# A change to a kernel

A Trainium2 kernel in raw Bass. Each change is traced through the code before it is run; then its result is given, and at the end why.

## The inputs

From the reference program:

~~~python
D_MODEL = 1024
BATCH = 1
SEQ = 512
DEPTH = 2
CTX_LEN = 256
GRID_W = 64
Q_BLOCK = 128
ROPE_THETA = 10000.0
EPS = 1e-6
F_GROUPS = 4
F_GROUP_DIM = 128
F_WIDTH = F_GROUPS * F_GROUP_DIM
MLA_HEADS = 8
MLA_Q_RANK = 256
MLA_KV_RANK = 256
MLA_NOPE_DIM = 64
MLA_ROPE_DIM = 32
MLA_QK_DIM = MLA_NOPE_DIM + MLA_ROPE_DIM
MLA_V_DIM = 64
MLA_WIDTH = MLA_HEADS * MLA_V_DIM
GQA_HEADS = 8
GQA_KV_HEADS = 2
GQA_GROUP = GQA_HEADS // GQA_KV_HEADS
GQA_HEAD_DIM = 64
GQA_WIDTH = GQA_HEADS * GQA_HEAD_DIM
GQA_KV_WIDTH = GQA_KV_HEADS * GQA_HEAD_DIM
N_BRANCHES = 3
D_FF = 4 * D_MODEL
N_MOD = 6
KV_COLS = MLA_KV_RANK + MLA_ROPE_DIM + 2 * GQA_KV_WIDTH
KV_SPLITS = (MLA_KV_RANK, MLA_KV_RANK + MLA_ROPE_DIM, MLA_KV_RANK + MLA_ROPE_DIM + GQA_KV_WIDTH)
REST_SPLITS = (F_WIDTH, F_WIDTH + MLA_Q_RANK, F_WIDTH + MLA_Q_RANK + GQA_WIDTH)
IN_COLS = KV_COLS + F_WIDTH + MLA_Q_RANK + GQA_WIDTH + N_BRANCHES * D_MODEL
HEAD_DIM = 64
N_A_LAYERS = DEPTH // 2
MEM_HEADS = 4
def setup_inputs(seed=0):
    out = dict(first_inputs(seed))
    for name, value in second_inputs(seed + 1).items():
        if name != "x":
            out[name + "_2"] = value
    return out
def setup_inputs(seed=0):
    import zlib
    import numpy as np
    out = dict(_drawn_inputs(seed))
    spreads = {}
    factors = {'ctx': 7.273,
     'b_ada': 4.072,
     'b_gate': 8.0,
     'mla_q_g': 8.0,
     'mla_kv_g': 8.0,
     'w_uq': 6.29,
     'w_uk': 6.879,
     'gqa_q_g': 8.0,
     'gqa_k_g': 8.0,
     'a_norm_2': 3.991,
     'a_q_norm_2': 8.0,
     'a_k_norm_2': 7.757,
     'a_lambda_q1_2': 3.689,
     'a_subln_2': 7.095,
     'kv_norm_2': 8.0,
     'b_norm_2': 8.0,
     'mem_norm_2': 8.0,
     'mem_q_norm_2': 8.0,
     'mem_k_norm_2': 8.0}
    for name, (base, spread) in spreads.items():
        noise = np.random.default_rng([zlib.crc32(name.encode()), seed]).standard_normal(out[name].shape)
        drawn = base * np.exp(spread * noise) if base else spread * noise
        out[name] = __import__('jax').numpy.asarray(drawn.astype(out[name].dtype))
    for name, factor in factors.items():
        out[name] = (out[name] * factor).astype(out[name].dtype)
    return out
~~~

## The kernel

This version passes the check below. Parts that the changes do not touch are left out, as marked.

~~~python
from collections import namedtuple
from contextlib import ExitStack, contextmanager
import itertools
from math import sqrt
import numpy as np
import concourse.bass as bass
from concourse import mybir
F32 = mybir.dt.float32
F32R = mybir.dt.float32r
I32 = mybir.dt.int32
ALU = mybir.AluOpType
ACT = mybir.ActivationFunctionType
AX_X = mybir.AxisListType.X
ds = bass.ds
P = 128
D = 1024
KD = D // P
S, M = 512, 256
T = S + M
XT, CT, NT = S // P, M // P, T // P
DEPTH = 2
EPS = 1e-6
H = 8
NOPE, ROT, QK = 64, 32, 96
HD = 64
KVH = 2
KV_COLS = 256 + ROT + 2 * KVH * HD
F_COL = KV_COLS
CQ_COL = F_COL + 512
QG_COL = CQ_COL + 256
GATE_COL = QG_COL + 512
REST = GATE_COL - KV_COLS
KR_COL, KG_COL, VG_COL = 256, 256 + ROT, 256 + ROT + KVH * HD
# ... lines 34 to 52 left out
        self.sem, self.n = sem, 0
class Chain:
    def __init__(self, sem):
        self.sem, self.base, self.k = sem, 0, 0
    def link(self, eng, ins):
        self.k += 1
        ins.then_inc(self.sem, 1)
        eng.wait_ge(self.sem, self.base + self.k)
# ... lines 61 to 73 left out
def bc(ap, axis, n):
    v = ap.unsqueeze(axis)
    shape = list(v.shape)
    shape[axis] = n
    return v.to_broadcast(shape)
def build(nc, A, out):
    ctx = ExitStack()
    with ctx:
        def sb(name, *shape, dt=F32):
            return ctx.enter_context(nc.sbuf_tensor(name, [P, *shape], dt))
        places = {}
# ... lines 85 to 89 left out
        def signal(name):
            return Signal(ctx.enter_context(nc.semaphore(name)))
        @contextmanager
        def block(join=True):
            yield Lanes(nc)
            if join:
                nc.all_engine_barrier()
        X = placed("X", NT, D)
        HT = placed("HT", KD, T)
        ring = [placed(f"ring{s}", SLOT) for s in range(SLOTS)]
        U = placed("U", 34128)
        ident = sb("ident", P)
        rope = sb("rope", XT, 96)
# ... lines 103 to 105 left out
        grow = sb("grow", 2, HD)
# ... lines 107 to 109 left out
        def view(at, *shape):
            n = int(np.prod(shape))
            v = U[:, at:at + n]
            if len(shape) == 2:
                return v.rearrange("p (a b) -> p a b", b=shape[1])
            if len(shape) == 3:
                return v.rearrange("p (a b c) -> p a b c", b=shape[1], c=shape[2])
            return v
        P1 = view(0, NT, GATE_COL)
        O = view(0, NT, D)
# ... lines 120 to 126 stand in the diff
        at_att = at_ft + 8 * T
        ATT = 30144 - at_att
        GB_ROWS = view(at_ft, 2, D)
        G_ROWS = view(at_ft + 2 * D, 2, D)
        at_xn = at_ft + 4 * D
        XN = view(at_xn, D)
        XN_SPARE = view(at_ft, D)
        ps = ctx.enter_context(nc.psum_tensor("ps", [P, 8, 512], F32))
# ... lines 135 to 140 left out
        mm_done = signal("mm_done")
        evac_done = signal("evac_done")
        act_done = signal("act_done")
        dve_done = signal("dve_done")
# ... lines 145 to 147 left out
        xn_ready = signal("xn_ready")
# ... lines 149 to 159 left out
        dft_loaded = signal("dft_loaded")
# ... lines 161 to 179 left out
        x_stored = signal("x_stored")
# ... lines 181 to 196 left out
        j_split = signal("j_split")
        v_rounded = signal("v_rounded")
        v_split = signal("v_split")
        o_taken = signal("o_taken")
# ... lines 201 to 206 stand in the diff
        p_cast = signal("p_cast")
        mac_loaded = [signal(f"mac_loaded{i}") for i in range(2)]
        mac_freed = signal("mac_freed")
        mac_summed = signal("mac_summed")
# ... lines 211 to 217 left out
        dve_chain = Chain(ctx.enter_context(nc.semaphore("dve_chain")))
# ... lines 219 to 224 left out
        def slot(s, k, n, at=0):
            return ring[s][:, at:at + k * n].rearrange("p (k n) -> p k n", n=n)
        def columns(w, k, width, base=0):
# ... lines 228 to 232 left out
        def split_operand(src, hi, lo, n):
            with block() as b:
                @b.scalar
                def _(act):
                    for k in range(KD):
                        act.activation(hi[:, k, 0:n], src[:, k, 0:n], ACT.Copy).then_inc(act_done.sem, 1)
                @b.vector
                def _(dve):
                    for k in range(KD):
                        dve.wait_ge(act_done.sem, act_done.n + k + 1)
                        last = dve.tensor_tensor(lo[:, k, 0:n], src[:, k, 0:n], hi[:, k, 0:n].bitcast(F32), ALU.subtract)
                    dve_chain.link(dve, last)
# ... lines 245 to 257 left out
        def gemm(G, mms, evac, depth, split=None, join=True, ready=None, loads=None, macs=None, behind=None, between=None, pieced=None, given=False, beside=None, middle=None):
            n, parts, issue = streams[at_stream[0]]
            at_stream[0] += 1
            with block(join) as b:
# ... lines 262 to 310 left out
                if split:
                    name, cols, hi, pieces, *more = split
                    scale = more[0] if more else (None, None)
# ... lines 314 to 377 left out
                    sp.dma_start(rope[:, :, :], A["rope"].rearrange("(t p) c -> p t c", p=P)).then_inc(loaded.sem, 16)
                @b.scalar
                def _(act):
                    cc = stat[:, 0:16].rearrange("p (k c) -> p k c", c=2)
                    with nc.allow_non_contiguous_dma("columns of the conditionings"):
                        act.dma_start(cc[:, :, 0:1], A["c"].rearrange("a (k p) -> p k a", p=P)).then_inc(c_loaded.sem, 16)
                        act.dma_start(cc[:, :, 1:2], A["c_ctx"].rearrange("(k p a) -> p k a", p=P, a=1)).then_inc(c_loaded.sem, 16)
                    act.wait_ge(c_loaded.sem, 32)
                    act.activation(stat[:, 16:32], stat[:, 0:16], ACT.Silu).then_inc(sil_ready.sem, 1)
                @b.gpsimd
                def _(pool):
                    for sg in credited:
                        pool.sem_inc(sg.sem, CREDIT)
                @b.vector
                def _(dve):
                    dve.memset(cst[:, 0:1], EPS)
                    dve.memset(cst[:, 1:2], 1.0)
                    for i in range(2):
                        for j in range(2):
                            dve.memset(pick[:, i, j:j + 1], 1.0 if i == j else 0.0)
# ... lines 398 to 403 left out
                def _(pe):
                    pe.wait_ge(bias_loaded.sem, 48)
                    for l in range(DEPTH):
                        last = pe.transpose(ps[:, 7, l * 6 * KD:(l + 1) * 6 * KD], BIAS[0:6 * KD, l, :],
                                            ident[0:6 * KD, 0:6 * KD])
                    last.then_inc(bias_turned.sem, 1)
                @b.vector
                def _(dve):
                    dve.wait_ge(bias_turned.sem, 1)
                    turned = ps[:, 7, 0:DEPTH * 6 * KD].rearrange("p (l j) -> p l j", l=DEPTH)
                    for c in range(2):
                        for part in range(6):
                            js = slice(part * KD, (part + 1) * KD)
                            last = dve.tensor_scalar(modc[:, :, js, c], turned[:, :, js], float(part % 3 == 1), None, ALU.add)
                    dve_chain.link(dve, last)
# ... lines 419 to 439 left out
                def _(dve):
                    dve.wait_ge(mod_turned.sem, 1)
                    m = modc[:, 0, 0:2 * KD, :]
                    dve.tensor_tensor(m, m, ps[:, 7, 0:4 * KD].rearrange("p (a b) -> p a b", b=2),
                                      ALU.add).then_inc(mod_ready.sem, 1)
# ... lines 445 to 566 left out
        ROOT = stat[:, 240:336]
        def inverse_root(dve, v, n):
            r, half = ROOT[:, 0:n], stat[:, 336:336 + n]
            dve_chain.link(dve, dve.reciprocal(r, r))
            dve_chain.link(dve, dve.tensor_tensor(half, r, r, ALU.mult))
            dve_chain.link(dve, dve.tensor_tensor(half, half, v, ALU.mult))
            dve_chain.link(dve, dve.tensor_scalar(half, half, -0.5, 1.5, ALU.mult, ALU.add))
            dve_chain.link(dve, dve.tensor_tensor(v, r, half, ALU.mult))
# ... lines 575 to 607 left out
        def turn_tile(pe, p, n, xn, bank, warm=0):
# ... lines 609 to 628 left out
        def place_in_halves(act, p, l, part, t, bank):
# ... lines 630 to 632 left out
            for half in range(2):
                ks = range(half * KD // 2, (half + 1) * KD // 2)
                for k in ks:
                    last = act.activation(HT[:, k, tokens], ps[:, bank + k // 4, k % 4 * P:(k % 4 + 1) * P], ACT.Identity,
                                          scale=modc[:, l, (part + 1) * KD + k, who:who + 1],
# ... lines 638 to 657 left out
        def gain_tile(act, p, n, t, bank):
            tokens = slice(t * P, (t + 1) * P)
            act.wait_ge(turn_done.sem, p.turned + n + 1)
            for k in range(KD):
                last = act.activation(HT[:, k, tokens], ps[:, bank + k // 4, k % 4 * P:(k % 4 + 1) * P], ACT.Identity,
                                      scale=gains[:, int(t >= XT), k:k + 1])
# ... lines 664 to 676 left out
        def first_ht():
            p = tile_pass(NT, NT)
            ada_biases()
            with block(False) as b:
# ... lines 681 to 691 left out
                def _(act):
# ... lines 693 to 696 left out
                    for t in range(NT):
# ... lines 698 to 700 left out
                        if t == 4:
                            act.wait_ge(ring_full[0].sem, 16)
                            for q in range(4):
                                act.activation(PROJECT_W[0][:, first_piece(q)], ring[0][:, first_piece(q)],
                                               ACT.Copy).then_inc(w_rounded[0].sem, 1)
                    copied(3)
                @b.gpsimd
                def _(pool):
                    for q in range(4):
                        pool.wait_ge(w_rounded[0].sem, q + 1)
                        pool.tensor_tensor(LO[0][:, first_piece(q)], ring[0][:, first_piece(q)],
                                           PROJECT_W[0][:, first_piece(q)].bitcast(F32), ALU.subtract).then_inc(w_split[0].sem, 1)
# ... lines 713 to 716 left out
                def _(sp):
                    store_hi(sp, p)
                @b.scalar
                def _(act):
                    act.wait_ge(mod_ready.sem, 1)
                    for t in range(NT):
                        place_tile(act, p, 0, 0, t, 2 * (t % 2), HALF)
                        act.wait_ge(half_placed.sem, t + 1)
                        round_tile(act, p, t)
                @b.gpsimd
                def _(pool):
                    for t in range(NT):
                        rest_tile(pool, p, t)
# ... lines 730 to 741 left out
        def half_beside(p):
            def halves(dve, u):
                if u == 0:
                    for t in range(NT):
                        place_half(dve, p, t)
# ... lines 747 to 753 stand in the diff
                                                                           *weight_parts(s, PROJECT_W, width, k, 0, width))])]
            def evac(b, n):
                @b.scalar
                def _(act):
                    def body(i):
# ... lines 759 to 857 stand in the diff
            dve_chain.link(dve, dve.tensor_reduce(sums, v, AX_X, ALU.add))
            dve_chain.link(dve, dve.tensor_scalar(sums, sums, 1.0 / width, EPS, ALU.mult, ALU.add))
        def turn(dve, src, first, second, cos, sin, tmps, done=None):
            a, c, d, e = tmps
            dve.tensor_tensor(a, first, cos, ALU.mult)
# ... lines 863 to 871 left out
        def tmp4(*shape, places=None):
            n = int(np.prod(shape))
            out = []
            for i in range(4):
# ... lines 876 to 880 left out
                out.append(v)
            return out
        def grouped(nt, nq):
            return (P1[:, 0:nt, KG_COL:VG_COL].rearrange("p t (h d) -> p t h d", d=HD),
# ... lines 885 to 908 stand in the diff
            places = [spare[:, at:at + S] for at in (0, S, 4 * T, 4 * T + S)]
            dve.tensor_tensor(kg, kg, bc(kg_sums, 3, HD), ALU.mult)
            dve_chain.link(dve, dve.tensor_tensor(qg, qg, bc(qg_sums, 3, HD), ALU.mult))
            for n, heads, src, g in ((nt, KVH, kg, 1), (nq, H, qg, 0)):
                gains = bc(bc(grow[:, g, :], 1, heads), 1, n)
                dve_chain.link(dve, dve.tensor_tensor(src, src, gains, ALU.mult))
            for heads, src in ((KVH, kg), (H, qg)):
                for t in range(0, XT, 2):
                    two = src[:, t:t + 2]
# ... lines 918 to 920 left out
        def latents(nt, nq):
            jobs = []
            for j in (2, 3, 0, 1):
                n, col = (nt, j * P) if j < 2 else (nq, CQ_COL + (j - 2) * P)
                jobs.append(([P1[:, t, col:col + P] for t in range(n)], j, n * P))
            with block(False) as b:
                @b.tensor
                def _(pe):
                    for n, (srcs, _, _) in enumerate(jobs):
                        pe.wait_ge(latents_scaled.sem, latents_scaled.n + 1 + n // 2)
                        pe.wait_ge(evac_done.sem, evac_done.n + n - 3)
                        for i, src in enumerate(srcs):
                            last = pe.transpose(ps[:, LATENT_BANKS[n] + i // 4, (i % 4) * P:(i % 4 + 1) * P], src, ident[:, :])
                        last.then_inc(mm_done.sem, 1)
                @b.scalar
                def _(act):
                    for n, (_, j, cols) in enumerate(jobs):
                        act.wait_ge(mm_done.sem, mm_done.n + n + 1)
                        src = ps[:, LATENT_BANKS[n]:LATENT_BANKS[n] + 2, :].rearrange("p a b -> p (a b)")[:, 0:cols]
                        act.activation(CTT[:, j, 0:cols], src, ACT.Identity,
                                       scale=gcol[:, j:j + 1]).then_inc(evac_done.sem, 1)
# ... lines 942 to 949 left out
        def up(nt, nq, sums_done):
# ... lines 951 to 953 left out
            groups = []
# ... lines 955 to 961 left out
            with block(False) as b:
                @b.tensor
                def _(pe):
# ... lines 965 to 967 left out
                    for g, (pairs, cols, _, _) in enumerate(groups):
# ... lines 969 to 971 left out
                        last.then_inc(mm_done.sem, 1)
                @b.scalar
                def _(act):
                    for g, (pairs, cols, dst, gain) in enumerate(groups):
                        act.wait_ge(mm_done.sem, mm_done.n + g + 1)
                        if g == 2 * nq:
                            act.wait_ge(kr_turned.sem, kr_turned.n)
# ... lines 979 to 981 left out
                        (act.activation(dst, src, ACT.Copy) if gain is None else
                         act.activation(dst, src, ACT.Copy, scale=gain)).then_inc(evac_done.sem, 1)
                @b.sync
                def _(sp):
                    sp.wait_ge(mm_done.sem, mm_done.n + len(groups))
                    for d in streams[at_stream[0]][2](sp, 0, 0):
                        d.then_inc(ring_full[0].sem, 16)
                @b.vector
                def _(dve):
                    dve.wait_ge(mm_done.sem, sums_done)
# ... lines 992 to 1000 left out
                    for t in range(0, XT, 2):
                        dve.wait_ge(evac_done.sem, evac_done.n + 2 * t + 4)
                        two = qm[:, t:t + 2]
                        turn(dve, two, two[:, :, :, 64:80], two[:, :, :, 80:96], bc(rope[:, t:t + 2, 0:16], 2, H),
                             bc(rope[:, t:t + 2, 16:32], 2, H),
                             [view(at_pr + i * 256, 2, H, 16) for i in range(4)], q_turned if t == XT - 2 else None)
                @b.gpsimd
                def _(pool):
                    kr = P1[:, 0:nt, KR_COL:KR_COL + ROT]
                    pool.wait_ge(kr_turned.sem, kr_turned.n)
                    for h in range(H):
                        last = pool.tensor_copy(KF[:, 0:nt, h, NOPE:QK], kr)
                    last.then_inc(ones_ready.sem, 1)
            ones_ready.n += 1
            q_turned.n += 1
            for s in range(2):
                ring_full[s].n += 16 * parts
            mm_done.n += len(groups)
            evac_done.n += len(groups)
        HB = 3
        PART = KD * 96
        homes = [("X", 0), ("X", 4 * T), ("U", at_ft + 4 * T)]
        QH, QL, KH, KL = [[rounded_view(f"{name}{i}", where, at + n * T, T) for i, (where, at) in enumerate(homes)]
# ... lines 1024 to 1029 left out
        PL = [rounded_view(f"p_lo{i}", "ring1", i * 512, 512) for i in range(PB - 1)] + [
            rounded_view(f"p_lo{PB - 1}", "U", at_pr + PB * 512, 512)]
        NM = view(at_pr + 3072, 2, NT)
# ... lines 1033 to 1044 left out
        def attend(l, nq):
# ... lines 1046 to 1055 left out
            row = lambda h: QH[h % HB][QK:QK + 1] if mla(h) else QL[h % HB][HD:HD + 1]
# ... lines 1057 to 1092 left out
            def early(*kinds):
# ... lines 1094 to 1404 left out
        def gated(l, nq, macs):
            halves = [(0, 512), (512, T)] if nq == NT else [(0, 512)]
            G, N, H2 = 3 * len(halves), KD, 2 * KD
# ... lines 1408 to 1432 left out
            def mms(s, g, d, u):
# ... lines 1434 to 1452 left out
            def evac(b, n):
                @b.scalar
                def _(act):
# ... lines 1456 to 1468 left out
                    for u in range(n):
                        for g, (br, (c0, c1)) in enumerate(order(u)):
                            act.wait_ge(mm_done.sem, mm_done.n + u * G + g + 1)
                            act.wait_ge(evac_done.sem, evac_done.n + u * G + g)
                            act.activation(SIG[c0 // 512][:, 0:c1 - c0], ps[:, 2 * (g % 3), 0:c1 - c0], ACT.Sigmoid,
                                           bias=bgate[:, 0, ds(u + br * KD, 1)]).then_inc(act_done.sem, 1)
# ... lines 1475 to 1492 left out
                def _(dve):
                    for j in range(KD):
                        dve.wait_ge(ot_rounded.sem, ot_rounded.n + j + 1)
                        dve.tensor_tensor(OT_LO[:, j, 0:nq * P], OT[:, j, 0:nq * P], OT_HI[:, j, 0:nq * P].bitcast(F32),
                                          ALU.subtract).then_inc(ot_split.sem, 1)
                    for u in range(n):
                        begun = set()
                        for g, (br, (c0, c1)) in enumerate(order(u)):
                            dve.wait_ge(act_done.sem, act_done.n + u * G + g + 1)
                            gate, y = SIG[c0 // 512][:, 0:c1 - c0], ps[:, 2 * (g % 3) + 1, 0:c1 - c0]
                            mix = MIX[:, u, c0:c1]
                            if c0 in begun:
                                dve_chain.link(dve, dve.tensor_tensor(gate, gate, y, ALU.mult))
                                dve.wait_ge(evac_done.sem, evac_done.n + u * G + g)
                                dve.tensor_tensor(mix, mix, gate, ALU.add).then_inc(evac_done.sem, 1)
# ... lines 1508 to 1510 left out
                            if g == 1:
                                macs.take(dve, u - 1)
                                macs.pieces(dve, u, 0, 2)
                            if g == 2:
                                macs.pieces(dve, u, 2, 4)
# ... lines 1516 to 1521 stand in the diff
                free(0)
                sp.dma_start(slot(0, KD, 512), rows(A["w_o"][l])[:, :, 0:512]).then_inc(ring_full[0].sem, 16)
                def residual():
                    sp.wait_ge(mm_done.sem, mm_done.n + N * G - len(halves))
                    x_again(sp, l)
                free(1, residual)
                sp.wait_ge(mac_stored.sem, 16 * (macs.row_base + 2))
                for who in range(2 - l):
                    sp.dma_start(G_ROWS[:, who, :], mod_d[l, who, 2 * D:3 * D].partition_broadcast(P)).then_inc(g_loaded.sem, 16)
# ... lines 1531 to 1559 left out
        def mix_norm(l, nq, G, macs):
            order = [(0, 0), (1, 0), (0, 1), (1, 1)] + [(t, h) for t in range(2, nq) for h in range(2)]
            turned_after = {(2, 1): 0, (3, 0): 1} if l else {(t, 0): t - 2 for t in range(2, nq)}
            place = {th: i for i, th in enumerate(order)}
# ... lines 1564 to 1569 left out
            with block(False) as b:
# ... lines 1571 to 1628 left out
                def _(act):
                    act.wait_ge(mixed.sem, mixed_now)
                    def first_weights():
                        act.wait_ge(ring_full[1].sem, ring_full[1].n + 16)
                        for q in range(W_PIECES // 2):
                            two = slice(q * 2 * WN // W_PIECES, (q + 1) * 2 * WN // W_PIECES)
# ... lines 1635 to 1685 left out
        CH = 4
        CHUNKS = DFF // (CH * P)
        WN = KD * CH * P
        W_PIECES = 8
# ... lines 1690 to 1699 left out
        def w2_chunk(sp, l, s, c, halves=1):
# ... lines 1701 to 1705 left out
        def mlp(l, nq, mix, wo_done_at):
# ... lines 1707 to 1709 left out
            G, Z = CH * nh, 2 * nq
# ... lines 1711 to 1768 left out
                    def _(sp):
                        sp.dma_start(x_d, X[:, 0:XT, :]).then_inc(x_stored.sem, 16)
# ... lines 1771 to 2017 left out
        MK = [X[:, XT:NT, 0:512], view(18432, CT, 512)]
# ... lines 2019 to 2101 left out
        def project2(tiles, width, src, dst, w_hi=None, join=True, ready=None, bank=0, behind=None, beside=None,
                     gain=None, by=("vector", "vector"), between=None, given=False):
# ... lines 2104 to 2128 left out
        def features(tiles, src, dst, func, w_hi, by="vector", beside=None, hi=None, lo=None, scale=1.0, join=True, gain=None,
                     ready=None, behind=None, bank=0, between=None, middle=None, loads=None):
# ... lines 2131 to 2147 left out
                    def _(pool):
                        for g in range(2 * tiles):
                            pool.wait_ge(evac_done.sem, evac_done.n + g + 1)
                            pool.tensor_tensor(lo[:, g, :], dst[:, g, :], hi[g][:, :].bitcast(F32), ALU.subtract)
# ... lines 2152 to 2171 left out
            def squares(self, dve, which):
                for i in which:
                    src, v = self.groups[i][0], self.sums[i]
                    for t in range(0, src.shape[1], 2):
                        two, sq = src[:, t:t + 2], self.spare(0, src[:, t:t + 2].shape[1:])
                        dve_chain.link(dve, dve.tensor_tensor(sq, two, two, ALU.mult))
                        dve_chain.link(dve, dve.tensor_reduce(v[:, t:t + 2], sq, AX_X, ALU.add))
# ... lines 2179 to 2265 left out
                    def _(act):
                        self.round(act, 1)
# ... lines 2268 to 2303 left out
            def turn(self, pe, t):
                turn_tile(pe, self.p, t, self.source(t), self.bank(t))
# ... lines 2306 to 2620 left out
            def ends(c):
                return c if jobs[c].mem else c + 1
# ... lines 2623 to 2627 left out
            def sums_at(c):
                return base[c + 1] if pairs else (5, 5, 7, 8)[c]
# ... lines 2630 to 3178 left out
            def behind(dve, slot_index):
                if slot_index == 0:
                    dve.wait_ge(evac_done.sem, made)
                    norms.squares(dve, range(2))
                    norms.means(dve)
                    norms.normed(dve)
                    norms.gained(dve)
                    dve.sem_inc(heads_normed.sem, 1)
# ... lines 3187 to 3197 left out
        def values_and_entry(entry):
# ... lines 3199 to 3205 left out
            def behind(dve, slot_index):
                if slot_index == 1:
                    entry.norm(dve, XT + 1)
            def beside(act, slot_index, g):
# ... lines 3210 to 3239 left out
                def _(act):
                    entry.place(act, XT + 1)
                @b.gpsimd
                def _(pool):
                    for t in range(XT, NT):
                        entry.rest(pool, t)
        def memory_and_queries(split_b, entry):
            def mms(s, g, d):
# ... lines 3248 to 3256 left out
            def evac(b, n):
                @b.scalar
                def _(act):
                    for s in range(2):
                        for g in range(4):
                            act.wait_ge(mm_done.sem, mm_done.n + s * 4 + g + 1)
                            dst = QM2[:, g, :] if s else MK[1][:, g % 2, g // 2 * 256:g // 2 * 256 + 256]
                            act.activation(dst, ps[:, g, 0:256], ACT.Copy).then_inc(evac_done.sem, 1)
            def ready(pe, g):
# ... lines 3266 to 3273 left out
        def gates_ahead(tiles, src, dst, w_hi, between, middle, beside, loads):
            with block(False) as b:
                @b.scalar
                def _(act):
                    act.wait_ge(ring_full[0].sem, ring_full[0].n + 16)
                    for q in range(4):
                        piece = slice(q * tiles * 2 * P, (q + 1) * tiles * 2 * P)
                        act.activation(w_hi[0][:, piece], ring[0][:, piece], ACT.Copy).then_inc(w_rounded[0].sem, 1)
# ... lines 3282 to 3303 left out
        now = first_ht()
        for l in range(DEPTH):
            last = l == DEPTH - 1
            nq = XT if last else NT
            def ready(pe, g):
                if l:
                    last_turn(pe, g, 2, XN)
                elif g + 2 < NT:
                    pe.wait_ge(half_placed.sem, g + 1)
                    turn_tile(pe, now, g + 2, XNS[:, g + 2, :], 2 * (g % 2))
                pe.wait_ge(ht_ready.sem, now.ht + g + 1)
            early = Macs([(1, part, half) for part in (0, 1) for half in range(2)], 2, 0, 1) if l == 0 else None
# ... lines 3316 to 3323 stand in the diff
            up(NT, nq, sums_done)
            attend(l, nq)
            macs = Macs([(l, part, half) for part in (2, 3, 4, 5) for half in range(2)], 1 if last else 2, 7)
            G = gated(l, nq, macs)
            mix, wo_done_at = mix_norm(l, nq, G, macs)
            now = mlp(l, nq, mix, wo_done_at)
        second_block()
def constants():
    def angles(d_rot):
        n = d_rot // 4
        freqs = (10000.0 ** (-np.arange(n, dtype=np.float32) / n)).astype(np.float32)
        r = np.repeat(np.arange(S // 64), 64).astype(np.float32)
        c = np.tile(np.arange(64), S // 64).astype(np.float32)
# ... lines 3337 to 3343 stand in the diff
    never = np.full((P, P), -2.0 ** 100)
    causal = np.concatenate([np.eye(P), np.where(k > q, never, 0), never, np.where(k < q, never, 0)], 1)
    sticks = np.concatenate([np.eye(P), np.where(k > q, 0, never), np.where(q >= k, -1, 0), np.full((P, P), -1)], 1)
    frequencies = (500000.0 ** (-np.arange(0, R2, 2, dtype=np.float32) / R2)).astype(np.float32)
    return {
        "sticks": sticks.astype(np.float32),
        "causal": causal.astype(np.float32),
# ... lines 3351 to 3357 stand in the diff
    import concourse.bacc as bacc
    from concourse.bass_utils import run_bass_kernel_spmd as run
    nc = bacc.Bacc("TRN2", target_bir_lowering=False, num_devices=1, dynamic_dma_scratch_size=1024)
    arrays, aps = {}, {}
# ... lines 3362 to 3369 left out
~~~

## The check

Each version is built for the chip and then run in the instruction-level simulator with its race detector on. The run must end, and the outputs must be finite and agree with the reference within bounds. A version can fail by a data race, a semaphore race, a deadlock, NaN or inf, wrong values, a read of memory that it has not written, or a refusal by the build. The simulator fills memory that was never written with NaN and refuses most reads of bytes that still belong to an earlier tile. The race detector takes semaphore waits and drains, with what follows from them, as order. Queue order serves between TensorE's matmuls and transposes, except in the row-tile case below; on another engine it does not order a compute instruction's write after an earlier compute instruction's read, whatever the distance. It also counts as data races, when nothing orders them, two engines on one PSUM bank and 32-partition quadrant, reads included; two matmuls from different row tiles of one tiling mode into one bank and quadrant; and two Pool instructions in which different Q7 cores both read or both write the same 16 partitions, the cores being counted from each operand's start partition. A wait on an engine's compute instruction covers its earlier compute instructions. Most reads of SBUF or PSUM bytes last written under another tensor's name are refused, padding included.

## Change 1, to the kernel above

~~~diff
--- before.py
+++ after.py
@@ -120,7 +120,11 @@
         MIX = view(0, KD, T)
         at_ot = NT * GATE_COL
         OT = view(at_ot, KD, T)
-        DFT = X[:, 0:XT, :].rearrange("p t (a n) -> p (t a) n", n=S)
+        spectrum = X[:, :, :].rearrange("p t d -> p (t d)")
+        DFT = spectrum[:, 0:2 * S].rearrange("p (e a n) -> p e a n", e=2, a=2)
+        DFT_C = spectrum[:, 2 * S:2 * S + M].rearrange("p (e n) -> p e n", e=2)
+        FOLD = spectrum[:, 2 * D:4 * D].rearrange("p (e a d) -> p e a d", e=2, a=2)
+        FOLD_C = spectrum[:, 4 * D:5 * D].rearrange("p (e d) -> p e d", e=2)
         at_ft = at_ot + KD * T
         FT = view(at_ft, 4, T)
         CTT = view(at_ft + 4 * T, 4, T)
@@ -201,6 +205,8 @@
         ones_ready = signal("ones_ready")
         q_turned = signal("q_turned")
         latents_scaled = signal("latents_scaled")
+        folded = signal("folded")
+        ft_ready = signal("ft_ready")
         kr_turned = signal("kr_turned")
         r_ready = signal("r_ready")
         w1_free = signal("w1_free")
@@ -747,7 +753,8 @@
             return halves
         HT_HI = rounded_view("ht_hi", "U", at_ot, KD, T)
         PROJECT_W = [rounded_view(f"project_w_hi{s}", "U", at_xn + D + s * KD * 320, KD * 320) for s in range(SLOTS)]
-        def project(nt, width, col, dst, join=True, ready=None, macs=None, given=False, beside=None, more=False):
+        def project(nt, width, col, dst, join=True, ready=None, macs=None, given=False, beside=None, more=False, behind=None,
+                    rooted=None):
             def mms(s, g, d):
                 tokens = slice(g * P, (g + 1) * P)
                 return [(4 + d, width, [p for k in range(KD) for p in parts(HT_HI[:, k, tokens], HT_LO[:, k, tokens],
@@ -759,99 +766,140 @@
                         for s in range(2):
                             for g in range(nt):
                                 d = s * nt + g
+                                if rooted:
+                                    rooted(act, i * 2 + s, g)
                                 act.wait_ge(mm_done.sem, i * (2 * nt) + mm_done.n + d + 1)
                                 act.activation(dst[:, g, ds(i * (2 * width) + col + s * width, width)],
                                                ps[:, 4 + d % 4, 0:width], ACT.Copy).then_inc(evac_done.sem, 1)
                     loop(n, body)
-            gemm(nt, mms, evac, 4, (("vector", "vector"), KD * width, PROJECT_W, 4), join, ready, None, macs, given=given, beside=beside)
+            gemm(nt, mms, evac, 4, (("vector", "vector"), KD * width, PROJECT_W, 4), join, ready, None, macs, behind, given=given, beside=beside)
             if macs and not more:
                 macs.pe(nc.tensor, 3)
                 macs.take(nc.vector, 3)
                 macs.all_taken(nc.tensor)
-        AB = [view(at_ft + 4 * T + 2 * P + i * 2 * S, 2, S) for i in range(2)]
+        AB = view(at_ft + 4 * T + 2 * P, 4, S)
+        AB_C = view(28864, 4, M)
+        PQ = [view(27840 + i * S, S) for i in range(2)]
         TRIG = view(at_ft + 4 * T, 2, P)
-        def fourier_loads(now):
+        def fourier_loads(now, nq):
             sp = nc.sync
             sp.wait_ge(xn_ready.sem, now.xn + NT)
             sp.wait_ge(x_stored.sem, x_stored.n)
-            sp.dma_start(DFT, A["dft_tokens"].rearrange("(t p) n -> p t n", p=P)).then_inc(dft_loaded.sem, 16)
+            sp.dma_start(spectrum[:, 0:2 * S + M], A["dft_tokens"]).then_inc(dft_loaded.sem, 16)
             sp.dma_start(TRIG[:, :, :], A["dft_features"].rearrange("(t p) n -> p t n", p=P)).then_inc(dft_loaded.sem, 16)
             dft_loaded.n += 32
+            halves_made = evac_done.n + 2 * nq
+            with block(False) as b:
+                @b.gpsimd
+                def _(pool):
+                    pool.wait_ge(xn_ready.sem, now.xn + NT)
+                    pool.wait_ge(x_stored.sem, x_stored.n)
+                    pool.wait_ge(evac_done.sem, halves_made)
+                    f = P1[:, :, F_COL:F_COL + 512]
+                    for e, op in enumerate((ALU.add, ALU.subtract)):
+                        pool.tensor_tensor(FOLD[:, e], f[:, 0:2], f[:, 2:4], op).then_inc(folded.sem, 1)
+                    if nq > XT:
+                        for e, op in enumerate((ALU.add, ALU.subtract)):
+                            pool.tensor_tensor(FOLD_C[:, e], f[:, 4], f[:, 5], op).then_inc(folded.sem, 1)
+            folded.n += 2 + 2 * (nq > XT)
         def fourier(nt):
-            groups = [(0, XT, S, 1, f) for f in range(4)] + [(XT, CT, M, S // M, f) for f in range(4) if nt > XT]
+            groups = [(0, f) for f in range(4)] + [(1, f) for f in range(4) if nt > XT]
             N = len(groups)
-            root_first = N == XT
-            def sums_at(i, trig):
-                return 2 * i + trig + 1 + max(0, i - 1)
-            def transform_at(i):
-                return 2 * min(i + 2, N) + i + 1
+            steps = [("sums", 0)]
+            for i in range(N):
+                steps += [("sums", i + 1)] if i + 1 < N else []
+                steps += [("transform", i)]
+            steps += [("ends", N)]
+            at = {step: n + 1 for n, step in enumerate(steps)}
+            ft_0 = ft_ready.n
+            def spectrum_of(c, f):
+                return AB_C[:, f, :] if c else AB[:, f, :]
             with block(False) as b:
                 @b.tensor
                 def _(pe):
                     def sums(i):
-                        t0, n, toks, step, f = groups[i]
+                        c, f = groups[i]
+                        n = (M if c else S) // 2
+                        feats = slice(f * P, (f + 1) * P)
+                        if i >= 4:
+                            pe.wait_ge(evac_done.sem, evac_done.n + at["sums", i - 4])
+                        for e in range(2):
+                            for a in range(1 if c else 2):
+                                last = pe.matmul(ps[:, i % 4, e * n:(e + 1) * n],
+                                                 FOLD_C[:, e, feats] if c else FOLD[:, e, a, feats],
+                                                 DFT_C[:, e, :] if c else DFT[:, e, a, :],
+                                                 start=(a == 0), stop=(a == (0 if c else 1)))
+                        last.then_inc(mm_done.sem, 1)
+                    def transform(i):
+                        c, f = groups[i]
+                        n = (M if c else S) // 2
+                        pe.wait_ge(evac_done.sem, evac_done.n + at["sums", i])
+                        if i >= 2:
+                            pe.wait_ge(evac_done.sem, evac_done.n + at["transform", i - 2])
+                        x = spectrum_of(c, f).rearrange("p (e n) -> p e n", e=2)
                         for trig in range(2):
-                            if i >= 2:
-                                pe.wait_ge(evac_done.sem, evac_done.n + sums_at(i - 2, trig))
-                            for k in range(n):
-                                last = pe.matmul(ps[:, 2 * (i % 2) + trig, 0:toks // 2 + 1],
-                                                 P1[:, t0 + k, F_COL + f * P:F_COL + (f + 1) * P],
-                                                 DFT[:, trig * XT + k, 0:S // 2 + 1:step],
-                                                 start=(k == 0), stop=(k == n - 1))
-                            last.then_inc(mm_done.sem, 1)
-                    def transform(i):
-                        toks = groups[i][2]
-                        pe.wait_ge(evac_done.sem, evac_done.n + sums_at(i, 1))
-                        for trig in range(2):
-                            last = pe.matmul(ps[:, 4 + i % 2, 0:toks], TRIG[:, trig, :], AB[i % 2][:, trig, 0:toks],
-                                             start=(trig == 0), stop=(trig == 1))
+                            last = pe.matmul(ps[:, 4 + i % 2, trig * n:(trig + 1) * n], TRIG[:, trig, :],
+                                             x[:, :, trig * n // 2:(trig + 1) * n // 2], start=True, stop=True)
+                        last.then_inc(mm_done.sem, 1)
+                    def ends(i):
+                        pe.wait_ge(evac_done.sem, evac_done.n + at["transform", i - 2])
+                        last = pe.matmul(ps[:, 4 + i % 2, 0:8], TRIG[:, 0, :], AB[:, :, 0:S // 4 + 1:S // 4], start=True, stop=True)
+                        if nt > XT:
+                            last = pe.matmul(ps[:, 4 + i % 2, 8:16], TRIG[:, 0, :], AB_C[:, :, 0:M // 4 + 1:M // 4], start=True,
+                                             stop=True)
                         last.then_inc(mm_done.sem, 1)
                     pe.wait_ge(dft_loaded.sem, dft_loaded.n)
-                    pe.wait_ge(evac_done.sem, evac_done.n)
-                    for i in range(N + 1):
-                        if i < N:
-                            sums(i)
-                        if i:
-                            transform(i - 1)
+                    pe.wait_ge(folded.sem, folded.n)
+                    for kind, i in steps:
+                        sums(i) if kind == "sums" else transform(i) if kind == "transform" else ends(i)
                 prepare_vector(b, NT, nt)
                 @b.scalar
                 def _(act):
-                    def sums(i):
-                        t0, n, toks, step, f = groups[i]
-                        half = toks // 2
-                        for trig in range(2):
-                            src, to = ps[:, 2 * (i % 2) + trig], AB[i % 2][:, trig]
-                            act.wait_ge(mm_done.sem, mm_done.n + sums_at(i, trig))
-                            act.activation(to[:, 0:half + 1], src[:, 0:half + 1], ACT.Copy, scale=sqrt(step))
-                            act.activation(to[:, half + 1:toks], src[:, half - 1:0:-1], ACT.Copy,
-                                           scale=(1 - 2 * trig) * sqrt(step)).then_inc(evac_done.sem, 1)
-                    def transform(i):
-                        t0, n, toks, step, f = groups[i]
-                        act.wait_ge(mm_done.sem, mm_done.n + transform_at(i))
-                        act.activation(FT[:, f, t0 * P:t0 * P + toks], ps[:, 4 + i % 2, 0:toks],
-                                       ACT.Copy).then_inc(evac_done.sem, 1)
-                    def roots():
-                        act.wait_ge(dve_done.sem, dve_done.n + 1)
-                        act.activation(ROOT[:, 0:72], RS[:, 0:72], ACT.Sqrt).then_inc(act_done.sem, 1)
-                    for i in range(N + 1):
-                        if i == 3 and root_first:
-                            roots()
-                        if i < N:
-                            sums(i)
-                        if i == 3 and not root_first:
-                            roots()
-                        if i:
-                            transform(i - 1)
+                    for kind, i in steps:
+                        act.wait_ge(mm_done.sem, mm_done.n + at[kind, i])
+                        if (kind, i) == ("transform", 0):
+                            act.wait_ge(kr_turned.sem, kr_turned.n + 1)
+                        if kind == "sums":
+                            c, f = groups[i]
+                            to = spectrum_of(c, f)
+                            act.activation(to, ps[:, i % 4, 0:to.shape[1]], ACT.Copy).then_inc(evac_done.sem, 1)
+                        elif kind == "transform":
+                            n = M if groups[i][0] else S
+                            if i >= 2:
+                                act.wait_ge(ft_ready.sem, ft_0 + i - 1)
+                            act.activation(PQ[i % 2][:, 0:n], ps[:, 4 + i % 2, 0:n], ACT.Copy).then_inc(evac_done.sem, 1)
+                        else:
+                            two = ps[:, 4 + i % 2, 0:16].rearrange("p (c f e) -> p c f e", c=2, e=2)
+                            last = act.activation(FT[:, :, 0:S // 2 + 1:S // 2], two[:, 0], ACT.Copy)
+                            if nt > XT:
+                                last = act.activation(FT[:, :, S:S + M // 2 + 1:M // 2], two[:, 1], ACT.Copy)
+                            last.then_inc(evac_done.sem, 1)
+                    act.wait_ge(dve_done.sem, dve_done.n + 1)
+                    act.activation(ROOT[:, 0:60], RS[:, 12:72], ACT.Sqrt).then_inc(act_done.sem, 1)
+                @b.gpsimd
+                def _(pool):
+                    for i, (c, f) in enumerate(groups):
+                        n = M if c else S
+                        out = FT[:, f, S:T] if c else FT[:, f, 0:S]
+                        p, q = [PQ[i % 2][:, trig * n // 2:(trig + 1) * n // 2] for trig in range(2)]
+                        pool.wait_ge(evac_done.sem, evac_done.n + at["transform", i])
+                        for e in range(2):
+                            k = slice(e * n // 4 + 1 - e, (e + 1) * n // 4)
+                            pool.tensor_tensor(out[:, 2 - e:n // 2:2], p[:, k], q[:, k], ALU.add)
+                            last = pool.tensor_tensor(out[:, n - 2 + e:n // 2:-2], p[:, k], q[:, k], ALU.subtract)
+                        last.then_inc(ft_ready.sem, 1)
             act_done.n += 1
             dve_done.n += 1
-            mm_done.n += 3 * N
-            evac_done.n += 3 * N
-            return mm_done.n - 3 * N + sums_at(N - 1, 1)
+            sums_done = mm_done.n + at["sums", N - 1]
+            mm_done.n += len(steps)
+            evac_done.n += len(steps)
+            ft_ready.n += N
+            return sums_done
         RS = stat[:, 128:128 + 96]
         TMP = view(at_att, 6144)
-        def squares(dve, src, sums, width):
+        def squares(dve, src, sums, width, place=None):
             shape = list(src.shape)[1:]
-            v = TMP[:, 0:int(np.prod(shape))]
+            v = (TMP if place is None else place)[:, 0:int(np.prod(shape))]
             v = (v.rearrange("p (a b c) -> p a b c", b=shape[1], c=shape[2]) if len(shape) == 3
                  else v.rearrange("p (a b) -> p a b", b=shape[1]))
             dve_chain.link(dve, dve.tensor_tensor(v, src, src, ALU.mult))
@@ -885,24 +933,44 @@
                     P1[:, 0:nq, QG_COL:GATE_COL].rearrange("p t (h d) -> p t h d", d=HD),
                     RS[:, 12:12 + 2 * nt].rearrange("p (a b) -> p a b", b=2),
                     RS[:, 24:24 + 8 * nq].rearrange("p (a b) -> p a b", b=8))
+        EARLY = view(27984, 1536)
+        def latents_early(nq):
+            ckv = P1[:, 0:NT, 0:256]
+            cq = P1[:, 0:nq, CQ_COL:CQ_COL + 256]
+            made = evac_done.n + 3 * nq
+            sums_made, rooted = dve_done.n + 1, act_done.n + 1
+            def behind(dve, slot_index):
+                if slot_index != 3:
+                    return
+                dve.wait_ge(evac_done.sem, made)
+                dve_chain.link(dve, dve.memset(RS[:, 0:72], 1.0))
+                squares(dve, ckv, RS[:, 0:NT], 256, EARLY)
+                squares(dve, cq, RS[:, 6:6 + nq], 256, EARLY)
+                dve.tensor_scalar(grow[:, 0, :], grow[:, 0, :], HD ** -0.5, None, ALU.mult).then_inc(dve_done.sem, 1)
+                dve.wait_ge(act_done.sem, rooted)
+                inverse_root(dve, RS[:, 0:12], 12)
+                dve.tensor_tensor(cq, cq, bc(RS[:, 6:6 + nq], 2, 256), ALU.mult).then_inc(latents_scaled.sem, 1)
+                dve.tensor_tensor(ckv, ckv, bc(RS[:, 0:NT], 2, 256), ALU.mult).then_inc(latents_scaled.sem, 1)
+                kr = P1[:, 0:XT, KR_COL:KR_COL + ROT]
+                turn(dve, kr, kr[:, :, 0:16], kr[:, :, 16:32], rope[:, :, 0:16], rope[:, :, 16:32],
+                     tmp4(XT, 16, places=[EARLY[:, i * 64:(i + 1) * 64] for i in range(4)]), kr_turned)
+            def root_early(act, slot_index, g):
+                if slot_index == 3 and g == 2:
+                    act.wait_ge(dve_done.sem, sums_made)
+                    act.activation(ROOT[:, 0:12], RS[:, 0:12], ACT.Sqrt).then_inc(act_done.sem, 1)
+            dve_done.n += 1
+            act_done.n += 1
+            return behind, root_early
         def prepare_vector(b, nt, nq):
             kg, qg, kg_sums, qg_sums = grouped(nt, nq)
-            ckv = P1[:, 0:nt, 0:256]
-            cq = P1[:, 0:nq, CQ_COL:CQ_COL + 256]
-            sums = [(ckv, RS[:, 0:nt], 256), (cq, RS[:, 6:6 + nq], 256), (kg, kg_sums, HD), (qg, qg_sums, HD)]
             @b.vector
             def _(dve):
                 dve.wait_ge(evac_done.sem, evac_done.n)
-                dve_chain.link(dve, dve.memset(RS[:, 0:72], 1.0))
-                for src, dst, width in sums:
-                    squares(dve, src, dst, width)
-                dve.tensor_scalar(grow[:, 0, :], grow[:, 0, :], HD ** -0.5, None, ALU.mult).then_inc(dve_done.sem, 1)
+                squares(dve, kg, kg_sums, HD)
+                squares(dve, qg, qg_sums, HD)
+                dve.sem_inc(dve_done.sem, 1)
                 dve.wait_ge(act_done.sem, act_done.n + 1)
-                inverse_root(dve, RS[:, 0:72], 72)
-                dve.tensor_tensor(cq, cq, bc(RS[:, 6:6 + nq], 2, 256), ALU.mult).then_inc(latents_scaled.sem, 1)
-                dve.tensor_tensor(ckv, ckv, bc(RS[:, 0:nt], 2, 256), ALU.mult).then_inc(latents_scaled.sem, 1)
-                kr = P1[:, 0:XT, KR_COL:KR_COL + ROT]
-                turn(dve, kr, kr[:, :, 0:16], kr[:, :, 16:32], rope[:, :, 0:16], rope[:, :, 16:32], tmp4(XT, 16), kr_turned)
+                inverse_root(dve, RS[:, 12:72], 60)
         def grouped_heads(dve, nt, nq):
             kg, qg, kg_sums, qg_sums = grouped(nt, nq)
             spare = X[:, :, :].rearrange("p t d -> p (t d)")
@@ -1516,6 +1584,7 @@
             def ready(pe, g):
                 if g == 0:
                     pe.wait_ge(hi_back.sem, hi_back.n)
+                    pe.wait_ge(ft_ready.sem, ft_ready.n)
                 if g in (1, 2):
                     pe.wait_ge(ot_split.sem, ot_split.n + 4 * g)
             def loads(sp, free):
@@ -3316,8 +3385,9 @@
             project(NT, KV_COLS // 2, 0, P1, False, ready, early, True, None if l else half_beside(now), True)
             if early:
                 early.first = -1
-            fourier_loads(now)
-            project(nq, REST // 4, KV_COLS, P1, False, macs=early)
+            fourier_loads(now, nq)
+            behind, root_early = latents_early(nq)
+            project(nq, REST // 4, KV_COLS, P1, False, macs=early, behind=behind, rooted=root_early)
             sums_done = fourier(nq)
             kr_turned.n += 1
             latents(NT, nq)
@@ -3337,7 +3407,15 @@
         a = np.concatenate([r[:, None] * freqs, c[:, None] * freqs], -1)
         return np.cos(a), np.sin(a)
     rope = np.concatenate([*angles(ROT), *angles(HD)], -1).astype(np.float32)
-    s = np.outer(np.arange(S), np.arange(S)) % S * (2 * np.pi / S)
+    def spectrum(n, gain):
+        row, out = np.arange(n // 2), []
+        for e in range(2):
+            angle = np.outer(row, np.arange(e, n // 2, 2)) % n * (2 * np.pi / n)
+            sine = np.sin(angle)
+            if e == 0:
+                sine[:, 0] = 1 - 2 * (row % 2)
+            out.append(gain * np.concatenate([np.cos(angle), sine], 1).reshape(-1, P, n // 2).transpose(1, 0, 2).reshape(P, -1))
+        return out
     f = np.outer(np.arange(P), np.arange(P)) % P * (2 * np.pi / P)
     scale = 1.0 / sqrt(S * P)
     q, k = np.mgrid[0:P, 0:P]
@@ -3351,7 +3429,7 @@
         "frequencies": frequencies,
         "ident": np.eye(P, dtype=np.float32),
         "rope": rope,
-        "dft_tokens": np.concatenate([np.cos(s), np.sin(s)]).astype(np.float32),
+        "dft_tokens": np.concatenate([*spectrum(S, 1.0), *spectrum(M, sqrt(S / M))], 1).astype(np.float32),
         "dft_features": (np.concatenate([np.cos(f), -np.sin(f)]) * scale).astype(np.float32),
     }
 def kernel(**inputs):
~~~

### Trace

1. Hunks in order.
   - Views: `DFT`, `DFT_C`, `FOLD` and `FOLD_C` go over X words 0:1024, 1024:1280, 2048:4096 and 4096:5120.
   - Signals: `folded` and `ft_ready` are new.
   - `project` gains `behind` and `rooted`, and passes `behind` to `gemm`.
   - `AB` becomes [4,512] at U 20416, `AB_C` is at 28864, and `PQ` is at 27840 and 28352.
   - `fourier_loads` gets a Pool block that folds F.
   - `fourier` is rewritten: banks 0-3 take sums, banks 4-5 take transforms and ends, and Pool assembles FT.
   - `squares` takes a place.
   - `latents_early` moves latent norms and kr rotation into slot 3 of the rest projection, with scratch at U 27984:29520.
   - `prepare_vector` keeps only the grouped heads.
   - `gated` waits `ft_ready`.
   - Main loop calls and the constants change.

2. Table layout. For S, each e gives 256 rows by 256 columns (128 cosines, 128 sines), reshaped to (2,128,256) and laid out as 512 words per partition. Two e make 1024 and two M tables of 128 make 256. That totals 1280, equal to `2 * S + M`. `DFT` splits 1024 as e=2, a=2, n=256, and `DFT_C` splits 256 as 2 by 128. The DMA source has the same shape and order.

3. Does the arithmetic survive the fold? Rows s and s+256 differ by the sign (-1)^k, so even k takes `f[:, 0:2] + f[:, 2:4]` and odd k takes the difference. Sums for feature group f land as [e][cos 128 | sin 128].
   - `transform` takes `x[:, :, 0:128]` with TRIG 0 and `x[:, :, 128:256]` with TRIG 1, 256 columns each, so p[e*128+j] belongs to frequency 2j+e.
   - Pool, e=0: k=1..127 goes to out 2..254 step 2 (127 each), with the mirror 510 down to 258 (127).
   - Pool, e=1: k=128..255 goes to out 1..255 (128), with the mirror 511 down to 257 (128).
   - Cosine is even and sine odd, so P+Q and P-Q are right.
   - Columns 0 and 256 come from `ends`: AB columns 0 and 128, the latter being the sine slot that holds 1-2*(row%2). For the context they are columns 0 and 64, to FT S and S+128.
   - The gain sqrt(S/M) equals the old `sqrt(step)` with step 2.
   
   Every column is written exactly once.

4. Counts in `fourier`. For N=4 the steps are sums0, sums1, transform0, sums2, transform1, sums3, transform2, transform3, ends: nine. PE and ACT walk the same list, with one `mm_done` and one `evac_done` increment per step, and both counters advance by `len(steps)`. For N=8 there are 17. ACT at transform i≥2 waits `ft_0 + i - 1`, meaning Pool finished group i-2, so the `PQ` slot is free. Pool's increment is on its last instruction and covers the earlier ones. No wait points forward in the list.

5. PSUM banks. sums(i) for i≥4 waits evacuation of sums(i-4), the same bank. transform(i) waits transform(i-2). ends uses bank 4 (N even) and waits transform(N-2). Its two matmuls both start in one bank. The Trainium skill's PSUM page says `first_mm` clears bits, not data, so columns 0:8 stay. In sums, the e=0 group is closed before e=1 starts, so that clear is harmless too. The removed PE wait on `evac_done.n`: transform(0) needs sums0's evacuation, which comes after every project evacuation on that counter, so bank 4 is clear. Banks 0-3 belonged to turns and mac work; the turns were consumed before the first projection finished, and `all_taken` follows the last macs.

6. `latents` waits `evac_done.n + n - 3`; do the shifted tails matter? PE has already waited for sums(N-1) through transform(N-1), so banks 0-3 are free at job 0. Old job 2 waited only through transform(N-2), which left bank 5 busy, so its pair cannot have been banks 4-5. Job 3 waits for everything, ends included. The shift closes. Latents write CTT over AB and TRIG only after their transposes' `mm_done`, which covers the earlier PE reads.

7. Fold timing. REST/4 is 320, so the chunks are 544:864, 864:1184, 1184:1504 and 1504:1824. F ends at 1056, so two chunks suffice and `halves_made` is `evac_done.n + 2*nq`. CQ ends at 1312, so three chunks are needed and `made` has `3*nq`. The fourth chunk writes 1504:1824, disjoint from the in-place scaling of cq, ckv and kr. Pool also waits `xn_ready` and `x_stored`, and the evacuation count puts it after the turns of the first projection. FOLD is written and read under X. Partitions match on every Pool operand, so each Q7 core keeps its own 16.

8. Slot 3. DVE waits three chunks, then memset, squares with links, and the grow scaling that increments `dve_done`. ACT at slot 3, g=2 waits it, takes the Sqrt and increments `act_done`. Could this lock? ACT first needs groups 0 and 1 of slot 3 from PE, hence that slot's weight split on DVE. It closes if `behind(3)` comes after that split, as its name suggests; the deciding `gemm` lines are left out. `loop` must also give Python integers for `slot_index == 3`; its definition is left out too. Pool's fold waits sit ahead of any Pool work of that project, whose printed split is by "vector".

9. Split root. Second half: `squares` ends in linked instructions, so `dve.sem_inc` follows completion. ACT roots RS 12:72 into ROOT 0:60, and `inverse_root` uses 60. With nq=4 the unused RS entries keep 1.0 from the early memset. ROOT 0:12 was consumed by linked DVE work before this second write, and ACT is ordered after it by `dve_done`.

10. Overlaps. EARLY 27984:29520 against PQ 27840:28864: ACT's transform0 waits `kr_turned.n + 1`, the end of DVE's use. AB_C is first written at sums4, later on ACT. TMP now reaches at most 23232+3072 = 26304, below PQ. PROJECT_W ends at 27328 if there are two slots. U has 34128 words, so 29888 fits. Who else holds 27840:29888 during the projection, or writes PQ in `up` while Pool finishes the last group, is in lines left out; KF, if it starts at `at_att` (23232), has 4608 words and would end exactly at 27840.

11. FT readers. PE in `gated` waits `ft_ready.n`, the full count. ACT's end columns are covered by the `evac_done` waits that follow. X reuse in `up` waits `sums_done`, set at sums(N-1), after which PE no longer reads DFT or FOLD.

12. Forecast. The arithmetic, counts and banks all close. The riskiest new access is ACT's write of `PQ` over `EARLY`, closed by `act.wait_ge(kr_turned.sem, kr_turned.n + 1)`. What stays open rests on unprinted buffer places and the position of `behind`. The version is expected to pass.

Verdict before the run: it passes the check (chance of passing: 73 in 100).

### Result

The version failed with a data race.

~~~text
RaceCondition: Single-core race (core 0)
WRITE(U) without proper synchronization with prior op READ(U) which is DVE instruction #228, but this WRITE is only synchronized with DVE instructions through #226.
Prior Instruction I-2085 : DVE TensorReduce wait:S[dve_chain]>=99 out=[dt.float32@stat_set+140:[[448, 128], [1, 12]]] in=[dt.float32@U_set+23232:[[34128, 128], [64, 12], [1, 64]]] op=AluOpType.add axis=AxisListType.X  update:S[dve_chain]++1
Current Instruction I-2396 :  PL TensorCopy wait:S[kr_turned]>=1 out=[dt.float32@U_set+23296:[[34128, 128], [768, 6], [1, 32]]] in=[dt.float32@U_set+256:[[34128, 128], [1824, 6], [1, 32]]] 
~~~

## Trying a fix

DVE #228 is the `TensorReduce` that ends `squares(dve, kg, kg_sums, HD)`: 12 sums at `stat` 140 (`RS` 12) from `TMP` at U 23232. The write is Pool's first `KF` copy in `up`, at 23232 + 64 = 23296, and its `kr_turned` wait covers DVE only through #226. `prepare_vector` used to turn kr after all squares. The change moved that turn into `latents_early` but left the grouped squares behind, so `kr_turned` no longer protects `TMP`. Pool needs `dve_done`, raised after both grouped squares. The same slip can catch ACT and DVE in `up`: they know only of Pool's group N-3, through ACT's last `PQ` wait, though `FT` and `PQ` have become Pool's. Unprinted places there likely touch them, so both take the full `ft_ready` count.

~~~diff
--- before.py
+++ after.py
@@ -1041,4 +1041,5 @@
                 @b.scalar
                 def _(act):
+                    act.wait_ge(ft_ready.sem, ft_ready.n)
                     for g, (pairs, cols, dst, gain) in enumerate(groups):
                         act.wait_ge(mm_done.sem, mm_done.n + g + 1)
@@ -1057,4 +1058,5 @@
                 @b.vector
                 def _(dve):
+                    dve.wait_ge(ft_ready.sem, ft_ready.n)
                     dve.wait_ge(mm_done.sem, sums_done)
                     for i in range(HB - 1):
@@ -1077,4 +1079,5 @@
                     kr = P1[:, 0:nt, KR_COL:KR_COL + ROT]
                     pool.wait_ge(kr_turned.sem, kr_turned.n)
+                    pool.wait_ge(dve_done.sem, dve_done.n)
                     for h in range(H):
                         last = pool.tensor_copy(KF[:, 0:nt, h, NOPE:QK], kr)
~~~

`dve_done.n` already counts the increment after the grouped squares, whose last reduction is linked, so both `TMP` readings precede Pool's copies. No cycle arises: Pool's assembly needs only evacuations queued earlier on ACT, and the grouped squares need nothing from `up`. No count or space changes. The remaining risk is a later reader or writer of `FT`, `PQ` or `EARLY` in left-out lines, or a layer 1 overlap that this first race hid. Chance of passing: 77 in 100.

The patched version passed the check.

The run confirms that the patched version passes; it was not run on a chip. The `dve_done` wait cures the fault. One detail of the try is wrong: `squares` ends in a linked `tensor_scalar` on the sums, and #228 is the reduction before it, the last read of `TMP` in that call. The two `ft_ready` waits add more order than the message calls for: they rest on a guess at left-out lines. They give up the overlap of ACT's and DVE's starts in `up` with Pool's last two assemblies.

## Why change 1 failed

The rule is the message's: a write needs synchronization with the earlier read. Before the change each `squares` ended in a link ahead of the signalling `turn`, so Pool's one wait covered all the scratch reads. A chip could be harmed: the Trainium skill's architecture page calls unsynced concurrent access a real hazard, and the copy could spoil the sums.

The trace in hindsight. Step 10 missed the overlap. It had both facts: "TMP now reaches at most 23232+3072 = 26304", and a KF that might start at `at_att` (23232). It compared TMP with `PQ` and KF with 27840, never TMP with KF.

The trace also never followed the moved `kr_turned` to all its waiters. It used the new position to close `EARLY` against `PQ`, but did not ask what Pool's wait in `up` had covered.

Step 9 checked that `dve_done` orders ACT's second Sqrt, and stopped there: Pool in `up` had no such wait. Step 12 was wrong to call ACT's write of `PQ` over `EARLY` the riskiest new access: that one was closed, and Pool's copy into `KF` over `TMP` was not. Its forecast of a pass was false too. Its open question about the position of `behind` did not stop the patched version.

To carry over. When a signalling instruction moves earlier on its engine, list every wait on that signal and check which later accesses on the same engine, scratch reads included, each wait used to cover.
